# Reordering the expert stages so expert 0 overlaps the next expert, with matching changes to weight-stream slots, block scratch and beats, plus a regrouped score bias matmul

A Trainium2 kernel in Tile, reviewed for correctness before it was run.

## The reference

~~~python
import math
import jax
import jax.numpy as jnp
from jax import lax
import numpy as np
D_MODEL = 1024
BATCH = 1
SEQ = 256
DEPTH = 2
N_A_LAYERS = DEPTH // 2
N_B_LAYERS = DEPTH - N_A_LAYERS
N_DENSE_FFN = (DEPTH + 1) // 2
N_MOE_FFN = DEPTH // 2
D_RNN = D_MODEL
RNN_BLOCKS = 8
RNN_BLOCK_W = D_RNN // RNN_BLOCKS
CONV_W = 4
LRU_C = 8.0
MEM_TOKENS = 256
MEM_HEADS = 4
MEM_HEAD_DIM = D_MODEL // 8
MEM_W = MEM_HEADS * MEM_HEAD_DIM
DIFF_HEADS = 8
DIFF_HEAD_DIM = D_MODEL // 16
DIFF_V_DIM = 2 * DIFF_HEAD_DIM
DIFF_QK_W = DIFF_HEADS * 2 * DIFF_HEAD_DIM
DIFF_V_W = DIFF_HEADS * DIFF_V_DIM
Q_BLOCK = 128
FFN_DIM = (7 * D_MODEL) // 2
N_EXPERTS = 8
TOP_K = 2
EXPERT_DIM = FFN_DIM
MOE_BLOCK = 256
LN_EPS = 1e-5
DEEPNORM_ALPHA = (2.0 * DEPTH) ** 0.25
DEEPNORM_BETA = (8.0 * DEPTH) ** -0.25
kernel_name = "yoco_rglru_diffattn_moe_deepnorm"
def layer_norm(x, g, b):
    xf = x.astype(jnp.float32)
    mu = jnp.mean(xf, -1, keepdims=True)
    var = jnp.mean(jnp.square(xf - mu), -1, keepdims=True)
    return ((xf - mu) * lax.rsqrt(var + LN_EPS) * g + b).astype(x.dtype)
def rms_norm(x, g):
    xf = x.astype(jnp.float32)
    return (xf * lax.rsqrt(jnp.mean(jnp.square(xf), -1, keepdims=True) + LN_EPS) * g).astype(x.dtype)
def memory_attention(q, mem, w_mem_kv):
    B, T, _ = q.shape
    kv = mem @ w_mem_kv
    k = kv[..., :MEM_W].reshape(B, -1, MEM_HEADS, MEM_HEAD_DIM)
    v = kv[..., MEM_W:].reshape(B, -1, MEM_HEADS, MEM_HEAD_DIM)
    qh = q.reshape(B, T, MEM_HEADS, MEM_HEAD_DIM)
    s = jnp.einsum('bthd,bmhd->bhtm', qh, k).astype(jnp.float32) * (MEM_HEAD_DIM ** -0.5)
    p = jax.nn.softmax(s, axis=-1).astype(v.dtype)
    o = jnp.einsum('bhtm,bmhd->bthd', p, v)
    return o.reshape(B, T, MEM_W)
def causal_depthwise_conv(u, w, b):
    out = lax.conv_general_dilated(
        u, w[:, None, :], window_strides=(1,), padding=[(CONV_W - 1, 0)],
        dimension_numbers=('NWC', 'WIO', 'NWC'), feature_group_count=u.shape[-1])
    return out + b
def rg_lru(u, w_r, b_r, w_i, b_i, lam):
    B, T, C = u.shape
    ub = u.reshape(B, T, RNN_BLOCKS, RNN_BLOCK_W)
    r = jax.nn.sigmoid(jnp.einsum('btnc,ncd->btnd', ub, w_r).reshape(B, T, C) + b_r)
    i = jax.nn.sigmoid(jnp.einsum('btnc,ncd->btnd', ub, w_i).reshape(B, T, C) + b_i)
    log_a = -LRU_C * r.astype(jnp.float32) * jax.nn.softplus(-lam.astype(jnp.float32))
    a = jnp.exp(log_a)
    mult = jnp.sqrt(-jnp.expm1(2.0 * log_a))
    mult = jnp.where((jnp.arange(T) == 0)[None, :, None], 1.0, mult)
    bx = mult * (i * u).astype(jnp.float32)
    def combine(left, right):
        a_l, b_l = left
        a_r, b_r2 = right
        return a_r * a_l, a_r * b_l + b_r2
    _, h = lax.associative_scan(combine, (a, bx), axis=1)
    return h.astype(u.dtype)
def recurrent_mixer(h, mem, w_in, conv_w, conv_b, w_r, b_r, w_i, b_i, lam, w_out, w_mem_kv):
    z = h @ w_in
    gate = jax.nn.gelu(z[..., :D_RNN])
    rec = causal_depthwise_conv(z[..., D_RNN:2 * D_RNN], conv_w, conv_b)
    rnn_out = rg_lru(rec, w_r, b_r, w_i, b_i, lam) * gate
    mem_out = memory_attention(z[..., 2 * D_RNN:], mem, w_mem_kv)
    return jnp.concatenate([rnn_out, mem_out], axis=-1) @ w_out
def differential_attention(q, k, v, lam_vecs, subln_g, lam_init):
    B, T = q.shape[0], q.shape[1]
    lv = lam_vecs.astype(jnp.float32)
    lam = jnp.exp(jnp.sum(lv[0] * lv[1])) - jnp.exp(jnp.sum(lv[2] * lv[3])) + lam_init
    slopes = jnp.exp2(-8.0 * (jnp.arange(DIFF_HEADS, dtype=jnp.float32) + 1.0) / DIFF_HEADS)
    pos = jnp.arange(T, dtype=jnp.float32)
    scale = DIFF_HEAD_DIM ** -0.5
    outs = []
    for start in range(0, T, Q_BLOCK):
        end = start + Q_BLOCK
        s = jnp.einsum('bqhcd,bkhcd->bhcqk', q[:, start:end], k[:, :end]).astype(jnp.float32) * scale
        dist = pos[start:end, None] - pos[None, :end]
        s = s - slopes[None, :, None, None, None] * dist
        s = jnp.where(dist >= 0, s, -jnp.inf)
        p = jax.nn.softmax(s, axis=-1)
        wgt = (p[:, :, 0] - lam * p[:, :, 1]).astype(v.dtype)
        outs.append(jnp.einsum('bhqk,bkhe->bqhe', wgt, v[:, :end]))
    o = jnp.concatenate(outs, axis=1)
    o = rms_norm(o, subln_g) * (1.0 - lam_init)
    return o.reshape(B, T, DIFF_V_W)
def diff_mixer(h, mem, k_sh, v_sh, w_q, lam_vecs, subln_g, w_out, w_mem_kv, lam_init):
    B, T, _ = h.shape
    q = h @ w_q
    q_diff = q[..., :DIFF_QK_W].reshape(B, T, DIFF_HEADS, 2, DIFF_HEAD_DIM)
    attn = differential_attention(q_diff, k_sh, v_sh, lam_vecs, subln_g, lam_init)
    mem_out = memory_attention(q[..., DIFF_QK_W:], mem, w_mem_kv)
    return jnp.concatenate([attn, mem_out], axis=-1) @ w_out
def swiglu(h, w13, w2):
    gu = h @ w13
    f = w2.shape[0]
    return (jax.nn.silu(gu[..., :f]) * gu[..., f:]) @ w2
def moe_swiglu(h, w_router, w13, w2):
    B, T, D = h.shape
    xt = h.reshape(-1, D)
    n_tok = xt.shape[0]
    logits = (xt @ w_router).astype(jnp.float32)
    top_v, top_e = lax.top_k(logits, TOP_K)
    gates = jax.nn.softmax(top_v, axis=-1)
    flat_e = top_e.reshape(-1)
    order = jnp.argsort(flat_e)
    sorted_e = flat_e[order]
    sorted_tok = order // TOP_K
    sorted_gate = gates.reshape(-1)[order].astype(xt.dtype)
    counts = jnp.bincount(flat_e, length=N_EXPERTS)
    padded = (counts + MOE_BLOCK - 1) // MOE_BLOCK * MOE_BLOCK
    start = jnp.cumsum(counts) - counts
    pstart = jnp.cumsum(padded) - padded
    dest = pstart[sorted_e] + jnp.arange(n_tok * TOP_K) - start[sorted_e]
    n_rows = n_tok * TOP_K + N_EXPERTS * MOE_BLOCK
    n_blocks = n_rows // MOE_BLOCK
    buf = jnp.zeros((n_rows, D), xt.dtype).at[dest].set(xt[sorted_tok])
    block_e = jnp.searchsorted(jnp.cumsum(padded), jnp.arange(n_blocks) * MOE_BLOCK, side='right')
    block_e = jnp.minimum(block_e, N_EXPERTS - 1)
    def expert_block(args):
        xb, e = args
        gu = xb @ w13[e]
        return (jax.nn.silu(gu[:, :EXPERT_DIM]) * gu[:, EXPERT_DIM:]) @ w2[e]
    yb = lax.map(expert_block, (buf.reshape(n_blocks, MOE_BLOCK, D), block_e))
    y_sorted = yb.reshape(n_rows, D)[dest] * sorted_gate[:, None]
    y = jax.ops.segment_sum(y_sorted, sorted_tok, num_segments=n_tok)
    return y.reshape(B, T, D)
def setup_inputs(seed: int = 0) -> dict:
    key = jax.random.key(seed)
    ks = jax.random.split(key, 32)
    D = D_MODEL
    def nrm(k, shape, scale):
        return jax.random.normal(k, shape, jnp.float32) * scale
    a_pow_c = jax.random.uniform(ks[9], (N_A_LAYERS, D_RNN), jnp.float32, 0.9, 0.999)
    a_base = a_pow_c ** (1.0 / LRU_C)
    a_lambda = jnp.log(a_base) - jnp.log1p(-a_base)
    return {
        "x": nrm(ks[0], (BATCH, SEQ, D), 1.0),
        "mem": nrm(ks[1], (BATCH, MEM_TOKENS, D), 1.0),
        "a_w_in": nrm(ks[2], (N_A_LAYERS, D, 2 * D_RNN + MEM_W), D ** -0.5),
        "a_conv_w": nrm(ks[3], (N_A_LAYERS, CONV_W, D_RNN), CONV_W ** -0.5),
        "a_conv_b": nrm(ks[4], (N_A_LAYERS, D_RNN), 0.01),
        "a_w_rgate": nrm(ks[5], (N_A_LAYERS, RNN_BLOCKS, RNN_BLOCK_W, RNN_BLOCK_W), RNN_BLOCK_W ** -0.5),
        "a_b_rgate": nrm(ks[6], (N_A_LAYERS, D_RNN), 0.1),
        "a_w_igate": nrm(ks[7], (N_A_LAYERS, RNN_BLOCKS, RNN_BLOCK_W, RNN_BLOCK_W), RNN_BLOCK_W ** -0.5),
        "a_b_igate": nrm(ks[8], (N_A_LAYERS, D_RNN), 0.1),
        "a_lambda": a_lambda,
        "a_w_out": nrm(ks[10], (N_A_LAYERS, D_RNN + MEM_W, D), (D_RNN + MEM_W) ** -0.5 * DEEPNORM_BETA),
        "w_kv_shared": nrm(ks[11], (D, DIFF_QK_W + DIFF_V_W), D ** -0.5),
        "b_w_q": nrm(ks[12], (N_B_LAYERS, D, DIFF_QK_W + MEM_W), D ** -0.5),
        "b_lambda": nrm(ks[13], (N_B_LAYERS, 4, DIFF_HEAD_DIM), 0.1),
        "b_subln_g": 1.0 + nrm(ks[14], (N_B_LAYERS, DIFF_V_DIM), 0.02),
        "b_w_out": nrm(ks[15], (N_B_LAYERS, DIFF_V_W + MEM_W, D), (DIFF_V_W + MEM_W) ** -0.5 * DEEPNORM_BETA),
        "mem_w_kv": nrm(ks[16], (DEPTH, D, 2 * MEM_W), D ** -0.5),
        "ffn_w13": nrm(ks[17], (N_DENSE_FFN, D, 2 * FFN_DIM), D ** -0.5),
        "ffn_w2": nrm(ks[18], (N_DENSE_FFN, FFN_DIM, D), FFN_DIM ** -0.5 * DEEPNORM_BETA),
        "moe_router": nrm(ks[19], (N_MOE_FFN, D, N_EXPERTS), D ** -0.5),
        "moe_w13": nrm(ks[20], (N_MOE_FFN, N_EXPERTS, D, 2 * EXPERT_DIM), D ** -0.5),
        "moe_w2": nrm(ks[21], (N_MOE_FFN, N_EXPERTS, EXPERT_DIM, D), EXPERT_DIM ** -0.5 * DEEPNORM_BETA),
        "ln_g": 1.0 + nrm(ks[22], (DEPTH, 2, D), 0.02),
        "ln_b": nrm(ks[23], (DEPTH, 2, D), 0.01),
    }
def reference(x, mem, a_w_in, a_conv_w, a_conv_b, a_w_rgate, a_b_rgate, a_w_igate, a_b_igate,
              a_lambda, a_w_out, w_kv_shared, b_w_q, b_lambda, b_subln_g, b_w_out, mem_w_kv,
              ffn_w13, ffn_w2, moe_router, moe_w13, moe_w2, ln_g, ln_b):
    h = x
    B, T, _ = x.shape
    k_sh = None
    v_sh = None
    for layer in range(DEPTH):
        if layer < N_A_LAYERS:
            i = layer
            y = recurrent_mixer(h, mem, a_w_in[i], a_conv_w[i], a_conv_b[i], a_w_rgate[i], a_b_rgate[i],
                                a_w_igate[i], a_b_igate[i], a_lambda[i], a_w_out[i], mem_w_kv[layer])
        else:
            j = layer - N_A_LAYERS
            if j == 0:
                kv = h @ w_kv_shared
                k_sh = kv[..., :DIFF_QK_W].reshape(B, T, DIFF_HEADS, 2, DIFF_HEAD_DIM)
                v_sh = kv[..., DIFF_QK_W:].reshape(B, T, DIFF_HEADS, DIFF_V_DIM)
            lam_init = 0.8 - 0.6 * math.exp(-0.3 * layer)
            y = diff_mixer(h, mem, k_sh, v_sh, b_w_q[j], b_lambda[j], b_subln_g[j], b_w_out[j],
                           mem_w_kv[layer], lam_init)
        h = layer_norm(DEEPNORM_ALPHA * h + y, ln_g[layer, 0], ln_b[layer, 0])
        if layer % 2 == 0:
            y = swiglu(h, ffn_w13[layer // 2], ffn_w2[layer // 2])
        else:
            y = moe_swiglu(h, moe_router[layer // 2], moe_w13[layer // 2], moe_w2[layer // 2])
        h = layer_norm(DEEPNORM_ALPHA * h + y, ln_g[layer, 1], ln_b[layer, 1])
    return h
_drawn_inputs = setup_inputs
def setup_inputs(seed=0):
    import zlib
    import numpy as np
    out = dict(_drawn_inputs(seed))
    spreads = {}
    factors = {'a_conv_b': 5.069,
     'a_b_rgate': 8.0,
     'a_b_igate': 8.0,
     'b_lambda': 8.0,
     'b_subln_g': 21.014}
    for name, (base, spread) in spreads.items():
        noise = np.random.default_rng([zlib.crc32(name.encode()), seed]).standard_normal(out[name].shape)
        drawn = base * np.exp(spread * noise) if base else spread * noise
        out[name] = jnp.asarray(drawn.astype(out[name].dtype))
    for name, factor in factors.items():
        out[name] = (out[name] * factor).astype(out[name].dtype)
    return out
~~~

## The kernel before

This version passed the check below.

Parts that the change does not touch are left out, as marked.

~~~python
import math
from collections import deque
from contextlib import ExitStack
import concourse.bass as bass
import concourse.tile as tile
from concourse import mybir
from concourse.bass import ds
from concourse._compat import with_exitstack
F32 = mybir.dt.float32
F32R = mybir.dt.float32r
BF16 = mybir.dt.bfloat16
I32 = mybir.dt.int32
AF = mybir.ActivationFunctionType
OP = mybir.AluOpType
AX = mybir.AxisListType
ET = mybir.EngineType
T = 256
D = 1024
KT = D // 128
FFN = 3584
NE = 8
ALPHA = 4.0 ** 0.25
EPS = 1e-5
LAM_INIT = 0.8 - 0.6 * math.exp(-0.3)
BIG = 1.0e6
NJ = FFN // 512
N_RAW = 4
N_PARTS = 5
N_EARLY = 4
class Stream:
    def __init__(self, nc, free, room):
        self.nc, self.free, self.room = nc, deque(free), deque(room)
        self.todo, self.loaded, self.ready, self.hold, self.retired = deque(), deque(), deque(), False, ()
    def add(self, ap, a, b, cols=False):
        self.todo.append((ap, a, b, cols))
    def add_plain(self, dst, src):
        self.todo.append((src, dst, None, None))
    def load(self):
        while self.todo and (self.todo[0][2] is None or self.free):
            ap, a, b, cols = self.todo.popleft()
            if b is None:
                self.nc.sync.dma_start(a, ap)
                continue
            slot = self.free.popleft()
            pool, name, again = slot
            v = pool.tile([128, 2048], F32, name=name)[:, :a * b].rearrange("p (a b) -> p a b", a=a)
            self.nc.sync.dma_start(v, ap() if callable(ap) else ap)
            halves = [v[:, :, h * b // 2:(h + 1) * b // 2] if cols else v[:, h * a // 2:(h + 1) * a // 2]
                      for h in range(2)] if a > 1 else [v]
            self.loaded.append((halves, slot))
    def split(self):
        nc = self.nc
        while self.room and not self.hold and (self.loaded or self.todo):
            self.load()
            halves, slot = self.loaded[0]
            src = halves.pop(0)
            if not halves:
                self.loaded.popleft()
                if slot[2] and slot not in self.retired:
                    self.free.append(slot)
            n, m = src.shape[1:]
            place = self.room.popleft()
            hi, lo = [place[0].tile([128, n, m], F32R, name=name) for name in place[1]]
            nc.scalar.activation(hi, src, AF.Copy)
            nc.vector.tensor_sub(lo, src, hi.bitcast(F32))
            self.ready.append((hi, lo, place))
            self.load()
    def take(self, n):
        self.split()
        got = [self.ready.popleft() for _ in range(n)]
        self.room += [place for _, _, place in got if place[2]]
        return [g[:2] for g in got]
    def get(self):
        return self.take(1)[0]
@with_exitstack
def trunk(ctx, tc, x, mem, a_w_in, a_conv_w, a_conv_b, a_w_rgate, a_b_rgate, a_w_igate, a_b_igate,
# ... lines 77 to 79 left out
    PE, ACT, DVE, POOL, SP = nc.tensor, nc.scalar, nc.vector, nc.gpsimd, nc.sync
    const = ctx.enter_context(tc.tile_pool(name="const", bufs=1))
    rawp = ctx.enter_context(tc.tile_pool(name="raw", bufs=N_RAW))
    parts = ctx.enter_context(tc.tile_pool(name="parts", bufs=N_PARTS))
    res = ctx.enter_context(tc.tile_pool(name="res", bufs=1))
    xr = ctx.enter_context(tc.tile_pool(name="xr", bufs=1))
    small = ctx.enter_context(tc.tile_pool(name="small", bufs=2))
    psum = ctx.enter_context(tc.tile_pool(name="psum", bufs=4, space=bass.MemoryType.PSUM))
    ctx.enter_context(tc.manual_schedule())
    def bank():
        return psum.tile([128, 512], F32, name="mm")
    turn_ = [0]
    def banks(which=None):
        turn_[0] ^= 1
        a = psum.tile([128, 1024], F32, name=f"acc{turn_[0] if which is None else which}", bufs=1)
        return [a[:, :512], a[:, 512:]]
    side, in_turn = deque(), [1]
    def tick(n=1):
        for _ in range(n):
            while side:
                g = side.popleft()
                try:
                    next(g)
                    side.append(g) if in_turn else side.appendleft(g)
                    break
                except StopIteration:
                    pass
    def drain(g=None):
        if g is None:
            while side:
                tick()
        else:
            for _ in g:
                pass
    def wslice(w, r0, nk, c0, nco):
        return w[r0:r0 + nk * 128, c0:c0 + nco].rearrange("(k p) f -> p k f", p=128)
    PLACE = {0: [(0, 0, 64)], 1: [(1, 0, 128), (1, 128, 64)], 5: [(5, 0, 64)], 6: [(6, 0, 64)], 7: [(7, 0, 64)]}
    for p in range(2, 5):
        PLACE[p] = [(p, 0, 128)]
    ids = {}
    def stages(p):
        for j in range(NJ + 1):
# ... lines 122 to 124 left out
            if j:
                yield (p, "w", j - 1)
    def chain(*places):
        out_ = []
        for p in places:
            s_ = list(stages(p))
            out_ = out_[:-1] + s_[:2] + out_[-1:] + s_[2:] if out_ else s_
        return out_
    def merge(a, b):
        out_, i = [], 0
        for n, x_ in enumerate(a):
            out_.append(x_)
            k = (n + 1) * len(b) // len(a)
            out_ += b[i:k]
            i = k
        return out_
    def join(a, b):
        return a[:-1] + b[:2] + a[-1:] + b[2:]
    moe_seq = join(chain(0, 2, 3), merge(chain(1), chain(7, 6, 5)))
    moe_seq = join(moe_seq, chain(4))
    assert moe_seq[-5] == (4, "w", NJ - 3)
    moe_seq.insert(-2, moe_seq.pop(-5))
    def expert_id(p):
        if p not in ids:
            ids[p] = nc.values_load(
                ord_i[0:1, p - 1:p], engines=[ET.SP], min_val=0, max_val=NE - 1,
                skip_runtime_bounds_check_because="one of the numbers 1 to 7, taken by a permutation")
        return ids[p]
    def stage_loads(seq):
        def rows_(w, p, r0, nk, c0, n):
            if p == 0:
                return wslice(w[0, 0], r0, nk, c0, n)
            return lambda: w[0, ds(expert_id(p), 1), r0:r0 + nk * 128, c0:c0 + n].rearrange(
                "o (k p) f -> p (o k) f", p=128)
        for p, kind, j in seq:
            for k in range(2):
# ... lines 161 to 163 left out
                elif kind == "w":
                    yield rows_(moe_w2, p, j * 512 + k * 256, 2, 0, D), 2, D
                else:
                    yield rows_(moe_w13, p, k * 512, 4, j * 512 + (FFN if kind == "u" else 0), 512), 4, 512
    gl = res.tile([128, KT, T], F32, name="h0")
    x_t = res.tile([128, 2, D], F32, name="h1")
    for t in range(2):
        SP.dma_start(x_t[:, t], x[0, t * 128:(t + 1) * 128, :])
    def stream():
        return Stream(nc, [(rawp, "raw", True)] * N_RAW, [(parts, ("w_hi", "w_lo"), True)] * N_PARTS)
    st = stream()
    def add_w(w, c0, n):
# ... lines 176 to 185 left out
    add_w(w_in, 0, 2)
    st.late = len(st.todo)
    add_w(w_in, 512, 2)
    add_w(w_in, 2048, 2)
# ... lines 190 to 211 left out
    jp = const.tile([128, 128], I32, name="jp")
    POOL.iota(jp, pattern=[[1, 128]], base=0, channel_multiplier=-1)
    rt = const.tile([128, KT, NE], F32, name="rt")
    POOL.dma_start(rt, moe_router[0].rearrange("(k p) e -> p k e", p=128))
    ident = const.tile([128, 128], F32, name="ident")
    DVE.tensor_scalar(ident, jp, 0.0, None, op0=OP.is_equal)
    before = const.tile([128, 128], BF16, name="before")
    DVE.tensor_scalar(before, jp, 0.0, None, op0=OP.is_gt)
    ones = const.tile([128, 128], BF16, name="ones")
    DVE.memset(ones, 1.0)
    slots = const.tile([128, 320], F32, name="slots")
    POOL.iota(slots, pattern=[[1, 320]], base=0, channel_multiplier=0, allow_small_or_imprecise_dtypes=True)
    b_rt = const.tile([128, NE], F32, name="b_rt")
    halves = const.tile([128, 8], F32, name="halves")
# ... lines 226 to 230 left out
    def transpose_split(src, hi, lo, t):
        for h in range(2):
            p = bank().rearrange("p (k c) -> p k c", k=4)
            for k in range(4):
                PE.transpose(p[:, k], src[:, (4 * h + k) * 128:(4 * h + k + 1) * 128], ident)
            c = slice(t * 128, (t + 1) * 128)
            ACT.activation(hi[:, 4 * h:4 * h + 4, c], p, AF.Copy)
            DVE.tensor_sub(lo[:, 4 * h:4 * h + 4, c], p, hi[:, 4 * h:4 * h + 4, c].bitcast(F32))
# ... lines 239 to 281 left out
    def ln_head(r, gb):
        stats = small.tile([128, 2, 6], F32, name="stats")
        for h in range(2):
            DVE.bn_stats(stats[:, h], r[:, h * 512:(h + 1) * 512])
        mv = small.tile([128, 2], F32, name="mv")
        DVE.bn_aggr(mv, stats)
        var = small.tile([128, 1], F32, name="var")
        DVE.tensor_scalar(var, mv[:, 1:2], EPS, None, op0=OP.add)
        rstd = small.tile([128, 1], F32, name="rstd", bufs=3)
# ... lines 291 to 307 left out
    act = pa.enter_context(tc.tile_pool(name="act", bufs=1))
    x_hi = xr.tile([128, KT, T], F32R, name="x_hi")
    x_lo = xr.tile([128, KT, T], F32R, name="x_lo")
    vec = act.tile([128, 73], F32, name="vec")
    k1 = act.tile([128, 4, T], F32, name="k1")
    v1 = act.tile([128, 2, 512], F32, name="v1")
    def mem_attention(at, nb, turned, q, k, v, go, kept):
# ... lines 315 to 317 left out
        def scores(h0):
            pair[h0] = banks()
            mx[h0] = at.tile([128, 2, 2], F32, name="mx")
# ... lines 321 to 328 left out
        def expo(h0):
            p[h0] = at.tile([128, D], F32, name="mem_t", bufs=nb).rearrange("p (i t m) -> p i t m", i=2, t=2)
            sm[h0] = at.tile([128, 2, 2], F32, name="sm")
# ... lines 332 to 386 left out
    mp = memp.enter_context(tc.tile_pool(name="memp", bufs=1))
    mem_hi = mp.tile([128, KT, T], F32R, name="mem_hi")
    mem_lo = mp.tile([128, KT, T], F32R, name="mem_lo")
    catp = ExitStack()
    cp = catp.enter_context(tc.tile_pool(name="cat", bufs=1))
    cat_hi = cp.tile([128, 12, T], F32R, name="cat_hi")
    cat_lo = cp.tile([128, 12, T], F32R, name="cat_lo")
    l0 = ExitStack()
    lp = l0.enter_context(tc.tile_pool(name="l0", bufs=1))
    lt = l0.enter_context(tc.tile_pool(name="l0t", bufs=2))
    rows = lp.tile([73, 128], F32, name="rows")
# ... lines 398 to 405 left out
    w_ri = lp.tile([128, 2, 8, 128], F32, name="w_ri")
    mem_t = [lt.tile([128, D], F32, name="mem_t") for _ in range(2)]
# ... lines 408 to 423 left out
    sp8 = lp.tile([128, 8], F32, name="sp8")
    nsp8 = lp.tile([128, 8], F32, name="nsp8")
    q0 = lp.tile([128, 4, T], F32, name="q0")
# ... lines 427 to 430 left out
    def softplus():
        lam = vec[:, 56:64]
        m, e, d, s, s2, q = (lp.tile([128, 8], F32, name=f"sp{i}") for i in range(6))
# ... lines 434 to 455 left out
    def rnn_half(n0, zp):
        u = lp.tile([128, 4, T], F32, name="u")
        ga = lp.tile([128, 4, T], F32, name="ga")
        gi = lp.tile([128, 4, T], F32, name="gi")
# ... lines 460 to 474 left out
        def decay(k):
# ... lines 476 to 478 left out
            a2 = lt.tile([128, T], F32, name="a2")
# ... lines 480 to 513 left out
    def rec_half(half):
        zp = lp.tile([128, 4, T + 3], F32, name="zp")
# ... lines 516 to 544 left out
    ma = mem_attention(lt, 2, [lp.tile([128, 1024], F32, name=f"pts{i}") for i in range(2)], q0, k1, v1, lambda: bool(got_v), kept)
# ... lines 546 to 569 left out
    h1 = res.tile([128, 2, D], F32, name="h0")
    for t, r, gb in w_out(lambda: load_gb(lp.tile([128, 2, D], F32, name="w_ri"), 0, 0),
                          (0, 1, 2, 3, 8, 9, 10, 11, 4, 5, 6, 7), {8: ma, 4: r1}, x_t,
                          lambda: lt.tile([128, D], F32, name="mem_t"),
# ... lines 574 to 584 left out
    dp = dn.enter_context(tc.tile_pool(name="dn", bufs=2))
    lnp = dn.enter_context(tc.tile_pool(name="ln1", bufs=2))
    dp1 = dn.enter_context(tc.tile_pool(name="dn1", bufs=1))
    gb = load_gb(dp1.tile([128, 2, D], F32, name="gb"), 0, 1)
    acc = [banks() for _ in range(2)]
    hid = {}
    def swiglu_pair(j, i):
        if i == 0:
            hid[j] = (dp.tile([128, 4, T], F32R, name="h_hi"), dp.tile([128, 4, T], F32R, name="h_lo"))
        g = w_piece(x_hi, x_lo)
        s = dp.tile([128, 2, T], F32, name="s")
# ... lines 596 to 598 left out
        a, b = hid[j]
        c = slice(2 * i, 2 * i + 2)
        ACT.activation(a[:, c], s, AF.Copy)
        DVE.tensor_sub(b[:, c], s, a[:, c].bitcast(F32))
    for j in range(NJ):
        for i in range(2):
            swiglu_pair(j, i)
            if j:
                for k in (2 * i, 2 * i + 1):
                    rows_part(acc, st.get(), *hid[j - 1], k, (0, 1), j == 1 and k == 0, False)
    st.room += [(dp1, (f"w_hi{i}", f"w_lo{i}"), False) for i in range(3)]
    w = st.take(4)
    st.hold = True
    h2 = res.tile([128, 2, D], F32, name="h1")
    for t in range(2):
        for k in range(4):
            rows_part(acc, w[k], *hid[NJ - 1], k, (t,), False, k == 3)
        r = residual(lnp.tile([128, D], F32, name="r"), acc[t], h1[:, t])
        ln_rows(r, gb, h2[:, t])
# ... lines 618 to 624 left out
    cp = catp.enter_context(tc.tile_pool(name="cat1", bufs=1))
    cat_hi = cp.tile([128, 12, T], F32R, name="cat_hi")
    cat_lo = cp.tile([128, 12, T], F32R, name="cat_lo")
    l1 = ExitStack()
    lp = l1.enter_context(tc.tile_pool(name="l1", bufs=1))
    l1t = ExitStack()
    lt = l1t.enter_context(tc.tile_pool(name="l1t", bufs=2))
    kd = lp.tile([128, 8, T], F32, name="kd")
    qd = lp.tile([128, 8, T], F32, name="qd")
    vd = lp.tile([128, 2, D], F32, name="vd")
    q1 = lp.tile([128, 4, T], F32, name="q1")
    wt = lp.tile([128, 8, 384], F32, name="wt")
# ... lines 637 to 641 left out
    dist = lp.tile([128, 384], BF16, name="dist")
    DVE.tensor_add(dist, nd, mask)
    tilt = lp.tile([128, 8, 128], BF16, name="tilt")
    for h in range(8):
        DVE.tensor_scalar(tilt[:, h], ident, 2.0 ** (2 - h), None, op0=OP.mult)
    lv = lp.tile([128, 4, 64], F32, name="lv")
    POOL.dma_start(lv.rearrange("p a b -> p (a b)"),
                   b_lambda[0].rearrange("a b -> (a b)")[None, :].to_broadcast([128, 256]))
    nlam = lp.tile([128, 1], F32, name="nlam")
    gsub = lp.tile([128, 1], F32, name="gsub")
    def lam():
        t2 = lp.tile([128, 2, 64], F32, name="t2")
        DVE.tensor_mul(t2, lv[:, 0:4:2], lv[:, 1:4:2])
        s2 = lp.tile([128, 2], F32, name="s2")
# ... lines 656 to 660 left out
        p = bank()[:, :NE]
        for k in range(KT):
            PE.matmul(p, lhsT=vec[:, 65 + k:66 + k].to_broadcast([128, 128]), rhs=rt[:, k], start=k == 0, stop=k == KT - 1)
        DVE.tensor_copy(b_rt, p)
    EX, SM = {}, {}
    SPAN = (slice(0, 128), slice(128, 384))
    def diff_scores(h):
        b = PB[h] = banks()
        for c in range(2):
            r = slice(c * 64, (c + 1) * 64)
            for t in range(2):
                PE.matmul(b[c][:, SPAN[t]], lhsT=tilt[:, h], rhs=dist[:, SPAN[t]], start=True, stop=False)
                PE.matmul(b[c][:, SPAN[t]], lhsT=qd[r, h, t * 128:(t + 1) * 128], rhs=kd[r, h, :128 * (t + 1)],
                          start=False, stop=True)
    MX, PB = {}, {}
    def diff_max(h):
        mx = MX[h] = lt.tile([128, 2, 2], F32, name="mx2")
        for c in range(2):
            for t in range(2):
                DVE.tensor_reduce(mx[:, t, c:c + 1], PB[h][c][:, SPAN[t]], axis=AX.X, op=OP.max)
        DVE.tensor_scalar(mx, mx, -(64.0 ** -0.5), None, op0=OP.mult)
    def diff_exp(h):
        mx, b = MX[h], PB[h]
        s = EX[h] = lt.tile([128, D], F32, name="mem_t", bufs=4)[:, :768].rearrange("p (c k) -> p c k", c=2)
        sm = SM[h] = lt.tile([128, 2, 2], F32, name="sm2")
        for t in range(2):
            for c in range(2):
                ACT.activation(s[:, c, SPAN[t]], b[c][:, SPAN[t]], AF.Exp, bias=mx[:, t, c:c + 1], scale=64.0 ** -0.5,
                               accum_out=sm[:, t, c:c + 1])
    def diff_weights(h):
# ... lines 691 to 693 left out
        for t in range(2):
            ks = SPAN[t]
            DVE.tensor_scalar(s[:, 0, ks], s[:, 0, ks], sm[:, t, 0:1], None, op0=OP.mult)
            DVE.scalar_tensor_tensor(s[:, 0, ks], s[:, 1, ks], sm[:, t, 1:2], s[:, 0, ks], op0=OP.mult, op1=OP.add)
# ... lines 698 to 702 left out
    def diff_softmax():
        lam()
        for n in range(11):
            while n < 8 and len(q_done) <= n // 2:
                yield
            if n >= 3:
# ... lines 709 to 721 left out
    def diff_out(h0):
# ... lines 723 to 725 left out
        def turn(t, sq):
# ... lines 727 to 729 left out
            og = lt.tile([128, 4, 128], F32, name="og", bufs=1)
            ACT.activation(og, p, AF.Copy, scale=gsub)
            c = slice(t * 128, (t + 1) * 128)
            ACT.activation(cat_hi[:, h0:h0 + 4, c], og, AF.Copy)
            DVE.tensor_sub(cat_lo[:, h0:h0 + 4, c], og, cat_hi[:, h0:h0 + 4, c].bitcast(F32))
        for t in range(2):
            o = bank()
            for i in range(4):
                h = h0 + i
                f = slice(i * 128, (i + 1) * 128)
                e = slice(h * 128, (h + 1) * 128)
                if t == 0:
                    PE.matmul(o[:, f], lhsT=wt[:, h, 0:128], rhs=vd[:, 0, e], start=True, stop=True)
                else:
                    PE.matmul(o[:, f], lhsT=wt[:, h, 128:256], rhs=vd[:, 0, e], start=True, stop=False)
                    PE.matmul(o[:, f], lhsT=wt[:, h, 256:384], rhs=vd[:, 1, e], start=False, stop=True)
            sq = lt.tile([128, 4, 128], F32, name="sq")
            ACT.activation(sq, o.rearrange("p (i e) -> p i e", i=4), AF.Square)
            ms = lt.tile([128, 4], F32, name="ms")
# ... lines 749 to 778 left out
    for c in range(2):
# ... lines 780 to 786 left out
        tick()
    st.free += [(xr, "x_hi", True), (xr, "x_lo", True)]
    for item in stage_loads(moe_seq):
        st.add(*item)
    rr = lp.tile([128, 2, D], F32, name="qd")
    rr = [rr[:, t] for t in range(2)]
    h3 = res.tile([128, 2, D], F32, name="h0")
    ahead = []
    for t, r, gb in w_out(lambda: load_gb(lp.tile([128, 2, D], F32, name="kd"), 1, 0),
# ... lines 796 to 801 left out
    hp = ctx.enter_context(tc.tile_pool(name="hp", bufs=1, side="right"))
    st.free += [(hp, "h3_hi", False), (hp, "h3_lo", False)]
    st.load()
    hT = lp.tile([128, 2, KT, 128], F32, name="vd")
# ... lines 806 to 816 left out
            ln_tail(*ahead[1], gb, h3[:, 1])
    l1.close()
    catp.close()
    pa.close()
    mo = ctx.enter_context(tc.tile_pool(name="mo", bufs=1))
    mw = ctx.enter_context(tc.tile_pool(name="mw", bufs=2))
    late = {}
    def mt():
        if "mt" not in late:
            assert not any(slot in early for _, slot in st.loaded) and not any(slot in early for slot in st.free)
            ep.close()
            late["mt"] = ctx.enter_context(tc.tile_pool(name="mt", bufs=2))
        return late["mt"]
    st.hold = False
    st.free.append((res, "h1", True))
    ep = ExitStack()
    rp = ep.enter_context(tc.tile_pool(name="early", bufs=1))
    early = [(rp, f"e{i}", True) for i in range(N_EARLY)]
    st.free += early
    st.load()
    S = lambda n, *shape: mo.tile([128, *shape], F32, name=n)
    lg = S("lg", 2, 8)
    for t in range(2):
        DVE.scalar_tensor_tensor(lg[:, t], lgp[:, t], ahead[t][1], b_rt, op0=OP.mult, op1=OP.add)
    i8 = slots[:, None, 0:8].to_broadcast([128, 2, 8])
    bc = lambda a: a[:, :, None].to_broadcast([128, 2, 8])
    m, oh = [], []
# ... lines 844 to 858 left out
    mb = mo.tile([128, 2, 8], BF16, name="mb")
    DVE.tensor_add(mb, oh[0], oh[1])
    ct = bank()
    PE.matmul(ct[:, 0:8], lhsT=before, rhs=mb[:, 0], start=True, stop=True)
    PE.matmul(ct[:, 8:16], lhsT=ones, rhs=mb[:, 0], start=True, stop=False)
    PE.matmul(ct[:, 8:16], lhsT=before, rhs=mb[:, 1], start=False, stop=True)
    for t in range(2):
        PE.matmul(ct[:, 16:24], lhsT=ones, rhs=mb[:, t], start=t == 0, stop=t == 1)
# ... lines 867 to 871 left out
    disp = mo.tile([128, 2, 7, 128], F32R, name="disp")
    GROUP = ([(0, 0, 64)], [(1, 0, 128)], [(1, 128, 64), (7, 0, 64)], [(6, 0, 64), (5, 0, 64)],
             [(2, 0, 128)], [(3, 0, 128)], [(4, 0, 128)])
    where = {b: (g, 64 * i) for g, bs in enumerate(GROUP) for i, b in enumerate(bs)}
    def dispatch(b, rank=rank):
        p, base, n = b
        g, c = where[b]
        for t in range(2):
            DVE.tensor_scalar(disp[:, t, g, c:c + n], slots[:, base:base + n], rank[:, t, p:p + 1], None,
                              op0=OP.is_equal)
    dispatch((0, 0, 64), val)
    ord_i = mo.tile([1, NE - 1], I32, name="ord_i")
    cs_i = mo.tile([1, NE + 1], I32, name="cs_i")
    fold = mo.tile([128, 64], F32, name="fold")
# ... lines 886 to 888 left out
    def plan():
# ... lines 890 to 896 left out
        q = NE - 1
        e7 = slots[:, 1:NE]
        key = S("key", q)
        DVE.scalar_tensor_tensor(key, cnt[:, 1:], 8.0, e7, op0=OP.mult, op1=OP.subtract)
# ... lines 901 to 907 left out
        DVE.tensor_tensor(sel, pos[:, None, :].to_broadcast([128, q, q]),
                          slots[:, 0:q, None].to_broadcast([128, q, q]), op=OP.is_equal)
        yield
        ordr = S("ordr", q)
# ... lines 912 to 958 left out
        h3_parts.extend(hp.tile([128, 2, D], F32R, name=f"h3_{s}") for s in ("hi", "lo"))
# ... lines 960 to 963 left out
            yield
        for t in range(2):
            ACT.activation(y[:, t], h3[:, t], AF.Copy, scale=ALPHA)
            yield
    class Block:
        def __init__(self, b):
            self.key, (self.place, self.base, self.n) = b, b
            self.group, self.col = where[b]
            self.wide = self.n == 128
            self.bank = int(self.place in (5, 6, 7))
            self.h, self.ready = {}, False
        def room(self, shape, dtype, name):
            if b_first is self:
                pool, name, bufs = mw, {"xs": "xg_hi", "gs": "sg", "us": "sg", "sh": "hd_hi", "hs": "hd_lo"}[name], None
            else:
                pool, bufs = mt(), {"xs": 3, "hs": 4}.get(name)
            return pool.tile(shape, dtype, name=name, **({"bufs": bufs} if bufs else {}))
    quick, slow, beat = deque(), deque(), [0]
    def step(q):
        while q:
            try:
                next(q[0])
                return
            except StopIteration:
                q.popleft()
    def beat_():
        beat[0] += 1
        step(quick)
        if beat[0] % 2:
            step(slow)
    def gather_first(b):
        b.x = b.room([128, KT, 128], F32R, "xs")
        for k0, n in ((0, 2), (2, 2), (4, 4)):
            p = bank()[:, :n * 64].rearrange("p (k c) -> p k c", k=n)
            for k in range(n):
                f = slice((k0 + k) * 128, (k0 + k + 1) * 128)
                for t in range(2):
                    PE.matmul(p[:, k], lhsT=h3[:, t, f], rhs=disp[:, t, b.group, 0:64].bitcast(F32),
# ... lines 1002 to 1004 left out
            DVE.tensor_sub(lo, p, hi.bitcast(F32))
    def gather(g0, wide, blocks):
        yield from gather_(g0, wide, blocks)
        for b in blocks:
            b.ready = True
    def gather_(g0, wide, blocks):
        for b in blocks:
            if b.wide:
                b.x = [mw.tile([128, KT, 128], F32R, name=f"xg_{s}") for s in ("hi", "lo")]
            else:
                b.x = b.room([128, KT, 128], F32R, "xs")
        ng = 1 if wide else 2
        for k2 in range(KT // 2):
            for s, src in enumerate(h3_parts):
                p = bank()[:, :ng * 256].rearrange("p (k g c) -> p k g c", k=2, g=ng)
                for k in range(2):
                    f = slice((2 * k2 + k) * 128, (2 * k2 + k + 1) * 128)
                    for t in range(2):
                        PE.matmul(p[:, k], lhsT=src[:, t, f], rhs=disp[:, t, g0:g0 + ng], start=t == 0, stop=t == 1)
                for b in blocks:
                    i = p[:, :, b.group - g0, b.col:b.col + b.n]
                    o = b.x[s][:, 2 * k2:2 * k2 + 2] if b.wide else b.x[:, 2 * k2:2 * k2 + 2, s * 64:(s + 1) * 64]
                    ACT.activation(o, i, AF.Copy)
                yield
    def project(o, b, w, kts, w_hi, w_lo, first, last):
        for i, kt in enumerate(kts):
            a, z = first and i == 0, last and i == len(kts) - 1
            for h in range(len(o)):
                f = slice(h * 512, (h + 1) * 512)
                if b.wide:
                    mm3(o[h], w[0][:, kt], w[1][:, kt], w_hi[:, i, f], w_lo[:, i, f], a, z)
                else:
                    PE.matmul(o[h], lhsT=w[:, kt], rhs=w_hi[:, i, f], start=a, stop=False)
                    PE.matmul(o[h], lhsT=w[:, kt], rhs=w_lo[:, i, f], start=False, stop=z)
    def hidden(b, j):
        yield
        if b.wide:
# ... lines 1042 to 1044 left out
            for i in range(4):
                PE.transpose(p[:, i], b.sg[:, i * 128:(i + 1) * 128], ident)
            hd = [mt().tile([128, 4, 128], F32R, name="hs", bufs=4) if (b.place, j) == (4, NJ - 1) else
                  mw.tile([128, 4, 128], F32R, name=f"hd_{s}") for s in ("hi", "lo")]
            hi, lo = hd
        else:
            h = b.room([128, 4, 64], F32, "sh")
            for src in (b.gs, b.us):
                p = bank()[:, :256].rearrange("p (i c) -> p i c", i=4)
                for i in range(4):
                    PE.matmul(p[:, i], lhsT=src[:, i * 128:(i + 1) * 128], rhs=fold, start=True, stop=True)
                if src is b.gs:
                    ACT.activation(h, p, AF.Silu)
                else:
                    DVE.tensor_mul(h, h, p)
                yield
            hd = b.room([128, 4, 128], F32R, "hs")
            hi, lo, p = hd[:, :, 0:64], hd[:, :, 64:], h
        ACT.activation(hi, p, AF.Copy)
        DVE.tensor_sub(lo, p, hi.bitcast(F32))
        b.h[j] = hd
    def back(b, pool, dtype=F32R, name="dt", bufs=1):
# ... lines 1067 to 1071 left out
        dt = pool.tile([128, T], dtype, name=name, bufs=bufs)
        ACT.activation(dt, pt, AF.Copy)
        return dt
    def onto_y(b, t, h, o):
        f = slice(h * 512, (h + 1) * 512)
        DVE.scalar_tensor_tensor(y[:, t, f], o, gate[:, t, b.place:b.place + 1], y[:, t, f], op0=OP.mult, op1=OP.add)
    def finish(b):
        dt = back(b, mw)
        yield
        for h in range(2):
            a = b.ys[:, h * 512:(h + 1) * 512]
            y_hi = mw.tile([128, 512], F32R, name="y_hi", bufs=1)
            y_lo = mw.tile([128, 512], F32R, name="y_lo", bufs=1)
# ... lines 1085 to 1088 left out
            for t in range(2):
                o = bank()
                c = slice(t * 128, (t + 1) * 128)
                PE.matmul(o, lhsT=dt[:, c], rhs=y_hi, start=True, stop=False)
                PE.matmul(o, lhsT=dt[:, c], rhs=y_lo, start=False, stop=True)
                onto_y(b, t, h, o)
                yield
    def run_stage(blocks, kind, j, s):
        if kind == "w":
            while any(j not in b.h for b in blocks):
                step(quick)
            for b in blocks:
                b.apart = b is not blocks[0]
                if b.apart:
                    b.acc = [bank(), bank()]
                elif j == 0:
                    b.acc = banks(b.bank)
            for k in range(4):
                w_hi, w_lo = s.get()
                for b in blocks:
                    project(b.acc, b, b.h[j], (k,), w_hi, w_lo, k == 0 and (b.apart or j == 0),
                            k == 3 and (b.apart or j == NJ - 1))
                beat_()
            for b in blocks:
                if b is last and j == NJ - 1:
                    return
                if j == 0 and b.apart or j == NJ - 1 and not b.apart:
                    b.ys = (mt() if b.apart or b.bank else mw).tile(
                        [128, D], F32, name="ys1" if b.apart else f"ys{b.bank * 2}", bufs=1)
                for h in range(2):
                    f = slice(h * 512, (h + 1) * 512)
                    if j and b.apart:
                        DVE.tensor_add(b.ys[:, f], b.ys[:, f], b.acc[h])
                    elif b.apart or j == NJ - 1:
                        ACT.activation(b.ys[:, f], b.acc[h], AF.Copy)
                if j == NJ - 1:
                    slow.append(finish(b))
            return
        o = [bank() for _ in blocks]
        for k in range(4):
            w_hi, w_lo = s.get()
            for b, p in zip(blocks, o):
                project([p], b, b.x, (2 * k, 2 * k + 1), w_hi, w_lo, k == 0, k == 3)
            beat_()
        for b, p in zip(blocks, o):
            if kind == "g":
                if b.wide:
                    b.sg = mw.tile([128, 512], F32, name="sg")
                    ACT.activation(b.sg, p, AF.Silu)
                else:
                    b.gs = b.room([128, 512], F32, "gs")
                    ACT.activation(b.gs, p, AF.Copy)
            else:
                if b.wide:
                    DVE.tensor_mul(b.sg, b.sg, p)
                else:
                    b.us = b.room([128, 512], F32, "us")
                    ACT.activation(b.us, p, AF.Copy)
                quick.append(hidden(b, j))
    def run_experts(seq, blocks, s, hooks):
        for n, (p, kind, j) in enumerate(seq):
            for f in hooks.get((p, kind, j), ()):
                f()
            run_stage(blocks[p], kind, j, s)
    blocks = {p: [Block(b) for b in bs] for p, bs in PLACE.items()}
    last, = blocks[4]
    last.bank = 1
    b_first, = blocks[0]
    gather_first(b_first)
    st.split()
    def ask(*a):
        return lambda: slow.append(gather(*a))
    def wait_slow():
        while slow:
            step(slow)
    def gathered(*bs):
        def wait():
            while not all(b.ready for b in bs):
                step(slow)
        return wait
    gb = []
    rows = []
    def late_rows():
        for name, v in (("gs", ln_g), ("us", ln_b)):
            for h in range(2):
                rows.append(mt().tile([128, 512], F32, name=name)[0:1])
                POOL.dma_start(rows[-1], v[1, 1:2, h * 512:(h + 1) * 512])
    def late_gb():
        def spread():
            gb.extend(mt().tile([128, D], F32, name="xs", bufs=3) for _ in range(2))
            for i, row in enumerate(rows):
                p = bank()
                PE.matmul(p, lhsT=slots[0:1, 1:2].to_broadcast([1, 128]), rhs=row, start=True, stop=True)
                yield
                ACT.activation(gb[i // 2][:, i % 2 * 512:(i % 2 + 1) * 512], p, AF.Copy)
        slow.append(spread())
    def retire():
        st.retired = early
        for slot in early:
            if slot in st.free:
                st.free.remove(slot)
    hooks = {
        (0, "u", 3): [ask(4, True, blocks[2])],
        (2, "g", 0): [gathered(*blocks[2])],
        (2, "u", 1): [ask(5, True, blocks[3])],
        (3, "g", 0): [gathered(*blocks[3])],
        (3, "g", 2): [retire],
        (3, "u", 2): [ask(1, True, blocks[1][:1])],
        (3, "u", 5): [ask(2, False, [blocks[1][1], blocks[7][0], blocks[6][0]])],
        (1, "g", 0): [gathered(*blocks[1], *blocks[6], *blocks[7])],
        (6, "u", 0): [ask(2, False, blocks[5])],
        (5, "g", 0): [gathered(*blocks[5])],
        (5, "u", 3): [ask(6, True, blocks[4])],
        (4, "g", 0): [gathered(*blocks[4]), late_rows],
        (4, "g", 3): [late_gb],
        (4, "u", NJ - 1): [wait_slow, lambda: setattr(last, "dt", back(last, mt(), F32, "sh", 2))],
    }
    slow.append(plan())
    run_experts(moe_seq, blocks, st, hooks)
    wait_slow()
    more = nc.values_load(cs_i[0:1, NE:NE + 1], min_val=0, max_val=2 * T,
                          skip_runtime_bounds_check_because="a count of at most 256 tokens")
    with tc.If(more > 0):
        rooms = {p: sum(b[2] for b in bs) for p, bs in PLACE.items()}
        most = {p: T if p < 2 else 2 * T // p for p in PLACE}
        for p, base in ((p, base) for p in PLACE for base in range(rooms[p], most[p], 128)):
            c = nc.values_load(cs_i[0:1, p:p + 1], min_val=0, max_val=2 * T,
                               skip_runtime_bounds_check_because="a count of at most 256 tokens")
            with tc.If(c > base - rooms[p]):
# ... lines 1218 to 1221 left out
                b.bank = 0
                for _ in gather(0, True, [b]):
                    pass
                ids.clear()
                seq = chain(p)
                s2 = stream()
                for item in stage_loads(seq):
# ... lines 1229 to 1231 left out
                wait_slow()
    fs = [slice(h * 512, (h + 1) * 512) for h in range(2)]
    ys = [mt().tile([128, 512], F32, name=n) for n in ("gs", "us")]
    ACT.activation(ys[0], last.acc[0], AF.Copy)
# ... lines 1236 to 1244 left out
    def rstd(var):
        r = small.tile([128, 1], F32, name="rstd", bufs=3)
        POOL.tensor_tensor(r, var, halves[:, 0:1], op=OP.pow)
        return r
    stats = small.tile([128, 2, 6], F32, name="stats")
    for h in range(2):
        DVE.bn_stats(stats[:, h], y[:, 0, fs[h]])
    mv = [small.tile([128, 2], F32, name="mv") for _ in range(2)]
    DVE.bn_aggr(mv[0], stats)
    var = [small.tile([128, 1], F32, name="var") for _ in range(2)]
    DVE.tensor_scalar(var[0], mv[0][:, 1:2], EPS, None, op0=OP.add)
    dev = [rstd(var[0])]
    scrap = mt().tile([128, D], F32, name="xs", bufs=3)
    less = small.tile([128, 1], F32, name="rstd", bufs=3)
# ... lines 1259 to 1270 left out
_INS = ["x", "mem", "a_w_in", "a_conv_w", "a_conv_b", "a_w_rgate", "a_b_rgate", "a_w_igate", "a_b_igate",
        "a_lambda", "a_w_out", "w_kv_shared", "b_w_q", "b_lambda", "b_subln_g", "b_w_out", "mem_w_kv",
        "ffn_w13", "ffn_w2", "moe_router", "moe_w13", "moe_w2", "ln_g", "ln_b"]
def kernel(**inputs):
    import numpy as _np
    import concourse.bacc as _bacc
    from concourse.bass_utils import run_bass_kernel_spmd as _run
    nc = _bacc.Bacc("TRN2", target_bir_lowering=False, num_devices=1)
    arrays, args = {}, []
    for name in _INS:
        a = _np.ascontiguousarray(inputs[name])
        arrays[f"in_{name}"] = a
        args.append(nc.dram_tensor(f"in_{name}", a.shape, mybir.dt.from_np(a.dtype), kind="ExternalInput").ap())
    args.append(nc.dram_tensor("out_0", (1, T, D), F32, kind="ExternalOutput").ap())
    with tile.TileContext(nc) as tc:
        trunk(tc, *args)
    r = _run(nc, [arrays], core_ids=[0])
    return r.results[0]["out_0"]
~~~

## The change

The first seven stages of expert 0 run alone. The rest of expert 0 is interleaved with the place-2 expert, so that weight traffic and small-block work overlap better. Routing and the place-2 gather advance on every beat of the head but its last. Early raw buffers become single-use, so their space passes to the `mt` pool as soon as they drain, and expert 0 moves to the second accumulator pair. In the differential attention, one 384-column bias matmul per component replaces two smaller ones.

~~~diff
--- before.py
+++ after.py
@@ -29,9 +29,9 @@
 N_EARLY = 4
 class Stream:
     def __init__(self, nc, free, room):
         self.nc, self.free, self.room = nc, deque(free), deque(room)
-        self.todo, self.loaded, self.ready, self.hold, self.retired = deque(), deque(), deque(), False, ()
+        self.todo, self.loaded, self.ready, self.hold = deque(), deque(), deque(), False
     def add(self, ap, a, b, cols=False):
         self.todo.append((ap, a, b, cols))
     def add_plain(self, dst, src):
         self.todo.append((src, dst, None, None))
@@ -47,17 +47,19 @@
             self.nc.sync.dma_start(v, ap() if callable(ap) else ap)
             halves = [v[:, :, h * b // 2:(h + 1) * b // 2] if cols else v[:, h * a // 2:(h + 1) * a // 2]
                       for h in range(2)] if a > 1 else [v]
             self.loaded.append((halves, slot))
+    def uses(self, slots):
+        return any(slot in slots for slot in list(self.free) + [slot for _, slot in self.loaded])
     def split(self):
         nc = self.nc
         while self.room and not self.hold and (self.loaded or self.todo):
             self.load()
             halves, slot = self.loaded[0]
             src = halves.pop(0)
             if not halves:
                 self.loaded.popleft()
-                if slot[2] and slot not in self.retired:
+                if slot[2]:
                     self.free.append(slot)
             n, m = src.shape[1:]
             place = self.room.popleft()
             hi, lo = [place[0].tile([128, n, m], F32R, name=name) for name in place[1]]
@@ -139,9 +141,11 @@
             i = k
         return out_
     def join(a, b):
         return a[:-1] + b[:2] + a[-1:] + b[2:]
-    moe_seq = join(chain(0, 2, 3), merge(chain(1), chain(7, 6, 5)))
+    head = 7
+    moe_seq = chain(0)[:head] + merge(chain(2), chain(0)[head:])
+    moe_seq = join(join(moe_seq, chain(3)), merge(chain(1), chain(7, 6, 5)))
     moe_seq = join(moe_seq, chain(4))
     assert moe_seq[-5] == (4, "w", NJ - 3)
     moe_seq.insert(-2, moe_seq.pop(-5))
     def expert_id(p):
@@ -666,13 +670,14 @@
     SPAN = (slice(0, 128), slice(128, 384))
     def diff_scores(h):
         b = PB[h] = banks()
         for c in range(2):
-            r = slice(c * 64, (c + 1) * 64)
-            for t in range(2):
-                PE.matmul(b[c][:, SPAN[t]], lhsT=tilt[:, h], rhs=dist[:, SPAN[t]], start=True, stop=False)
+            PE.matmul(b[c][:, :384], lhsT=tilt[:, h], rhs=dist, start=True, stop=False)
+        for t in range(2):
+            for c in range(2):
+                r = slice(c * 64, (c + 1) * 64)
                 PE.matmul(b[c][:, SPAN[t]], lhsT=qd[r, h, t * 128:(t + 1) * 128], rhs=kd[r, h, :128 * (t + 1)],
-                          start=False, stop=True)
+                          start=False, stop=t == 1)
     MX, PB = {}, {}
     def diff_max(h):
         mx = MX[h] = lt.tile([128, 2, 2], F32, name="mx2")
         for c in range(2):
@@ -822,17 +827,17 @@
     mw = ctx.enter_context(tc.tile_pool(name="mw", bufs=2))
     late = {}
     def mt():
         if "mt" not in late:
-            assert not any(slot in early for _, slot in st.loaded) and not any(slot in early for slot in st.free)
+            assert not st.uses(early)
             ep.close()
             late["mt"] = ctx.enter_context(tc.tile_pool(name="mt", bufs=2))
         return late["mt"]
     st.hold = False
     st.free.append((res, "h1", True))
     ep = ExitStack()
     rp = ep.enter_context(tc.tile_pool(name="early", bufs=1))
-    early = [(rp, f"e{i}", True) for i in range(N_EARLY)]
+    early = [(rp, f"e{i}", False) for i in range(N_EARLY)]
     st.free += early
     st.load()
     S = lambda n, *shape: mo.tile([128, *shape], F32, name=n)
     lg = S("lg", 2, 8)
@@ -969,16 +974,17 @@
         def __init__(self, b):
             self.key, (self.place, self.base, self.n) = b, b
             self.group, self.col = where[b]
             self.wide = self.n == 128
-            self.bank = int(self.place in (5, 6, 7))
+            self.bank = int(self.place in (0, 5, 6, 7))
             self.h, self.ready = {}, False
         def room(self, shape, dtype, name):
-            if b_first is self:
-                pool, name, bufs = mw, {"xs": "xg_hi", "gs": "sg", "us": "sg", "sh": "hd_hi", "hs": "hd_lo"}[name], None
+            if "mt" in late or not st.uses(early):
+                pool, bufs = mt(), {"xs": 3, "hs": 4}.get(name, 2)
             else:
-                pool, bufs = mt(), {"xs": 3, "hs": 4}.get(name)
-            return pool.tile(shape, dtype, name=name, **({"bufs": bufs} if bufs else {}))
+                pool, bufs = mw, 2
+                name = {"xs": "ys0", "gs": "sg", "us": "sg", "sh": "hd_hi", "hs": "hd_lo"}[name]
+            return pool.tile(shape, dtype, name=name, bufs=1 if name == "ys0" else bufs)
     quick, slow, beat = deque(), deque(), [0]
     def step(q):
         while q:
             try:
@@ -988,9 +994,9 @@
                 q.popleft()
     def beat_():
         beat[0] += 1
         step(quick)
-        if beat[0] % 2:
+        if beat[0] % 2 or beat[0] < 4 * head:
             step(slow)
     def gather_first(b):
         b.x = b.room([128, KT, 128], F32R, "xs")
         for k0, n in ((0, 2), (2, 2), (4, 4)):
@@ -1181,19 +1187,12 @@
                 PE.matmul(p, lhsT=slots[0:1, 1:2].to_broadcast([1, 128]), rhs=row, start=True, stop=True)
                 yield
                 ACT.activation(gb[i // 2][:, i % 2 * 512:(i % 2 + 1) * 512], p, AF.Copy)
         slow.append(spread())
-    def retire():
-        st.retired = early
-        for slot in early:
-            if slot in st.free:
-                st.free.remove(slot)
     hooks = {
-        (0, "u", 3): [ask(4, True, blocks[2])],
         (2, "g", 0): [gathered(*blocks[2])],
         (2, "u", 1): [ask(5, True, blocks[3])],
         (3, "g", 0): [gathered(*blocks[3])],
-        (3, "g", 2): [retire],
         (3, "u", 2): [ask(1, True, blocks[1][:1])],
         (3, "u", 5): [ask(2, False, [blocks[1][1], blocks[7][0], blocks[6][0]])],
         (1, "g", 0): [gathered(*blocks[1], *blocks[6], *blocks[7])],
         (6, "u", 0): [ask(2, False, blocks[5])],
@@ -1202,9 +1201,9 @@
         (4, "g", 0): [gathered(*blocks[4]), late_rows],
         (4, "g", 3): [late_gb],
         (4, "u", NJ - 1): [wait_slow, lambda: setattr(last, "dt", back(last, mt(), F32, "sh", 2))],
     }
-    slow.append(plan())
+    slow += [plan(), gather(4, True, blocks[2])]
     run_experts(moe_seq, blocks, st, hooks)
     wait_slow()
     more = nc.values_load(cs_i[0:1, NE:NE + 1], min_val=0, max_val=2 * T,
                           skip_runtime_bounds_check_because="a count of at most 256 tokens")
~~~

## The check

The check is the build for the chip, then a run in the instruction-level simulator with its race detector on. The run must end, and the outputs must be finite and agree with the reference within bounds. The ways it can end:

A. it passes
B. a data race: two accesses to the same memory (SBUF, PSUM or DRAM) that nothing orders, a PSUM bank conflict among them
C. a semaphore race: a wait that different increments can meet, or an increment or clear that is not ordered with a wait and can change what the wait sees
D. deadlock or hang: instructions wait on each other for ever, whether the build finds the cycle, the simulator stops, or the run times out
E. NaN or inf turns up in an output or on the way
F. wrong values: finite, but they differ from the reference by more than the check allows
G. a read of memory that was never written or still holds another tile's data, or an access out of bounds
H. the build refuses the kernel: no space, an operand or instruction that the hardware rules do not allow, or a check of the builder such as low-precision accumulation
I. the chip stops the program with an error

## The review, before the run

**Weight prefetch against the routing plan (least trusted).** `Stream.load` issues every load for which a slot is free. For places other than 0 it evaluates `ap()`, which calls `expert_id(p)` and emits `nc.values_load(ord_i[0:1, p - 1:p], ...)`. Nothing in `load` waits for `ord_i`. `ordr`, from which the order must come, is computed inside `plan()`, and that generator first advances at the first `beat_()` of `run_experts`.

- Position of the first dynamic load: `chain(0)[:head]` is g0, u0, g1, u1, w0, g2, u2, which is seven stages of two loads (indices 0 to 13). Index 14 is `(2, "g", 0)`, k=0. Previously that stage stood at position 20, so its first load was index 40.
- Slots: 4 raw, `x_hi`/`x_lo`, `h3_hi`/`h3_lo`, `h1` and 4 early make 13. The `st.load()` after `st.free += early` therefore reaches index 12.
- `st.split()` after `gather_first(b_first)`: `w_out` has returned its places, so with `N_PARTS = 5` the first five halves (0 to 4) are split by its end.
- Half 1 empties load 0, and its slot returns because `slot[2]` is true; index 13 loads. Half 3 empties load 1; index 14 loads and `expert_id(2)` runs.
- Loads 0 to 5 sit in raw and x slots, which recycle. The h3 slots are appended only after `w_out`.

So SP reads `ord_i` before `slow += [plan(), ...]` is even reached. A dependency tracker cannot order this read after a write that comes later in the code. The element is unwritten, and using it as an expert index would put the `moe_w13` DMA address out of range. `skip_runtime_bounds_check_because` removes the run-time guard on the loaded value. One slot fewer would not help: two gets free one more load, so the prefetch stays within a few beats of this point.

**`h3_hi`/`h3_lo` reuse.** `plan()` allocates `h3_parts` in the slots that hold loads 6 and 7. Half 15 is split around get 12. Plan now steps on every beat below 28, twice as fast as before. If too few yields precede the allocation and the hidden lines have no guard, the write would wait for a later split on the same engines. This is a deadlock risk that stays open.

**Early slots and `mt`.** Early slots are now `False`, so each serves one load. `room` tests `st.uses(early)` before `mt()`. `0w6` calls `mt()` for `ys2` much later, after the early loads (indices 9 to 12) are split. The assert holds.

**`ys0` as expert 0's input.** `b.x` takes the single `ys0` buffer in `mw`, 4 KiB in both uses. Its last read is `0u6`. The next tile of that tag is written at `2w6`, which the merge places later. Safe.

**Accumulators.** Expert 0 has bank 1, and places 2 and 3 have bank 0. `0w6` runs after `3u0` and before place 7 starts `acc1`. `2w6` is evacuated before `3w0` starts `acc0`. Safe.

**Score bias.** Each component has its own bank. One start matmul covers all 384 columns, then two disjoint accumulations follow. The Trainium skill, "PSUM — Partial Sum Buffer", says the starting matmul clears the bits of the whole bank and that the last flag has no observable effect. Moving `stop` to t=1 therefore leaves the sums unchanged. A builder that tracks open groups per column is a small risk. The c=0 and c=1 row halves write different banks. Safe.

**Shapes and numerics.** Scratch shapes and dtypes are as before, and expert 0's arithmetic is unchanged.

Chances: A 0.11, B 0.01, C 0.01, D 0.12, E 0.02, F 0.04, G 0.56, H 0.12, I 0.01.

Forecast: G

## The result

The version read memory that it had not written, or went out of bounds.

~~~text
RuntimeError: Attempt to read data for sbuf tensor ord_i_5631 (id: 640) accessed memory that's potentially conflicting with
  - v1_104 (line 317, id: 20)
~~~

## The repair

A later version passed the same check. Against the failing version:

~~~diff
--- before.py
+++ after.py
@@ -25,24 +25,27 @@
 BIG = 1.0e6
 NJ = FFN // 512
 N_RAW = 4
 N_PARTS = 5
 N_EARLY = 4
 class Stream:
     def __init__(self, nc, free, room):
         self.nc, self.free, self.room = nc, deque(free), deque(room)
         self.todo, self.loaded, self.ready, self.hold = deque(), deque(), deque(), False
+        self.known = False
     def add(self, ap, a, b, cols=False):
         self.todo.append((ap, a, b, cols))
     def add_plain(self, dst, src):
         self.todo.append((src, dst, None, None))
     def load(self):
         while self.todo and (self.todo[0][2] is None or self.free):
+            if callable(self.todo[0][0]) and not self.known:
+                return
             ap, a, b, cols = self.todo.popleft()
             if b is None:
                 self.nc.sync.dma_start(a, ap)
                 continue
             slot = self.free.popleft()
             pool, name, again = slot
             v = pool.tile([128, 2048], F32, name=name)[:, :a * b].rearrange("p (a b) -> p a b", a=a)
             self.nc.sync.dma_start(v, ap() if callable(ap) else ap)
             halves = [v[:, :, h * b // 2:(h + 1) * b // 2] if cols else v[:, h * a // 2:(h + 1) * a // 2]
@@ -911,18 +914,19 @@
         DVE.tensor_reduce(pos, cmp, axis=AX.X, op=OP.add)
         sel = S("sel", q, q)
         DVE.tensor_tensor(sel, pos[:, None, :].to_broadcast([128, q, q]),
                           slots[:, 0:q, None].to_broadcast([128, q, q]), op=OP.is_equal)
         yield
         ordr = S("ordr", q)
         POOL.tensor_mul(cmp, sel, e7[:, None, :].to_broadcast([128, q, q]))
         DVE.tensor_reduce(ordr, cmp, axis=AX.X, op=OP.add)
         POOL.tensor_copy(ord_i, ordr[0:1])
+        st.known = True
         yield
         tmp = S("tmp", 2, q, q)
         for t in range(2):
             POOL.tensor_tensor(tmp[:, t], sel, val[:, t, None, 1:].to_broadcast([128, q, q]), op=OP.mult)
         DVE.tensor_reduce(rank[:, :, 1:], tmp, axis=AX.X, op=OP.add)
         yield
         for bs in PLACE.values():
             for b in bs:
                 if b[0]:
@@ -1218,18 +1222,19 @@
                 where[key] = (0, 0)
                 dispatch(key)
                 b = Block(key)
                 b.bank = 0
                 for _ in gather(0, True, [b]):
                     pass
                 ids.clear()
                 seq = chain(p)
                 s2 = stream()
+                s2.known = True
                 for item in stage_loads(seq):
                     s2.add(*item)
                 for p_, kind, j in seq:
                     run_stage([b], kind, j, s2)
                 wait_slow()
     fs = [slice(h * 512, (h + 1) * 512) for h in range(2)]
     ys = [mt().tile([128, 512], F32, name=n) for n in ("gs", "us")]
     ACT.activation(ys[0], last.acc[0], AF.Copy)
     DVE.tensor_copy(ys[1], last.acc[1])
~~~

## Which parts matter

Each of these was run through the same check:

- only the part of the repair at lines 34 to 34 (from `def add(self, ap, a, b, cols=False):`) of the failing version: read memory that it had not written, or went out of bounds, as before
- only the part of the repair at lines 920 to 920 (from `yield`) of the failing version: read memory that it had not written, or went out of bounds, as before
- only the part of the repair at lines 1227 to 1227 (from `for item in stage_loads(seq):`) of the failing version: read memory that it had not written, or went out of bounds, as before
- the repair without its part at lines 40 to 40 (from `ap, a, b, cols = self.todo.popleft()`) of the failing version: read memory that it had not written, or went out of bounds, as before
- the repair without its part at lines 920 to 920 (from `yield`) of the failing version: was refused by the build ("IndexError: deque index out of range /   line 1138, in run_stage: w_hi, w_lo = s.get() /   line 79, in get: return self.take(1)[0]")
- the repair without its part at lines 1227 to 1227 (from `for item in stage_loads(seq):`) of the failing version: was refused by the build ("IndexError: deque index out of range /   line 1139, in run_stage: w_hi, w_lo = s.get() /   line 79, in get: return self.take(1)[0]")

## Why

**The fault.** The change moves the first load that needs a routed expert ahead of the point where the routing result exists. `Stream.load` issues a load whenever a slot is free. For a place other than 0, `ap()` calls `expert_id(p)`, which emits `nc.values_load(ord_i[0:1, p - 1:p], engines=[ET.SP], ...)`. Nothing in the failing version holds that call back until `ord_i` is written.

**The arithmetic.** Each stage counted here has two loads.

- Before the change, `(2, "g", 0)` stood at stage 20 of the sequence, so its first load was index 40.
- `chain(0)[:head]` with `head = 7` is g0, u0, g1, u1, w0, g2, u2. `merge` appends the first element of its first argument before any of its second, so `(2, "g", 0)` comes next. Its first load is now index 14.
- The slots are four raw, `x_hi`, `x_lo`, `h3_hi`, `h3_lo`, `h1` and four early, thirteen in all. On the visible lines, the `st.load()` after `st.free += early` reaches index 12.
- By the end of `st.split()` after `gather_first(b_first)` the five places hold the first five halves. The second of these halves empties load 0 and lets index 13 go. The fourth of these halves empties load 1 and lets index 14 go, which emits the `values_load`.

`slow += [plan(), gather(4, True, blocks[2])]` comes later in the code. `plan()` is first stepped in a `beat_()` after that, and only then reaches `POOL.tensor_copy(ord_i, ordr[0:1])`. The dependency tracker does not make a read that stands before the only write in the code wait for it.

A tile takes its slot at its first write, and `ord_i` had none. The bytes still counted as those of `v1`, a tile of the `act` pool opened earlier, so the simulator refused the read with `ord_i_5631` against `v1_104`.

The version before the change had no guard either. It passed because index 40 lay far enough behind `plan()`.

**The repair.** Its working line is the gate in `load`: `if callable(self.todo[0][0]) and not self.known: return`. Only loads of places other than 0 are callables. The flag `st.known = True` is set straight after the code that writes `ord_i`, so every `values_load` of `ord_i` is now emitted after that write. This cures the order rather than silencing the check.

The runs of parts agree.

- Without the gate, the old failure returns.
- With only the initial `self.known = False`, only the `plan()` line, or only the `s2` line, the old failure remains.
- Without `st.known = True`, the head's fourteen loads drain, the callable at the head of `todo` never goes, and `split()`, called by `s.get()`, indexes `self.loaded[0]` on an empty deque, which fits the message `deque index out of range`.
- Without `s2.known = True`, the overflow stream, whose loads for places above 0 are callables, starves in the same way. That line and the one in `plan()` are needed because of the gate; they do not remove the read.

The gate does not starve the main stream in the repaired version, which passed. With five places `split` runs five halves ahead, so by the same count the 25th get, the first of `(0, "u", 2)`, already needs index 14; the hook `(2, "g", 0): [gathered(*blocks[2])]` would come too late for it. `plan()` stands first in `slow` and is stepped on every beat before that get, so the flag can be set in time.

**Unconnected.** The score-bias matmul, `ys0`, the bank choice, `uses` and the single-use early slots are left unchanged by the repair, and the repaired version passed with them.

**Not settled.** The message names no reading instruction. The lines of `w_out` are left out, so the exact call that issued index 14 rests on counting. A smaller `head` or other slot counts were not run.

## On a chip

The fault would do harm on a chip, since the code emits the SP read before the write: SP would take leftover bytes as an expert number, `ids[p]` would keep that number, and the weight DMAs of place 2 would use it in their addresses. By the Trainium skill, "Debugging Trainium Hangs", a DMA to an invalid address can abort and hang the kernel; a number that happens to be in range could fetch the wrong expert's weights instead. Neither outcome was run.

## The review in hindsight

The review named the cause and chose the right letter. The deciding step was counting prefetch against code order: thirteen slots reach index 12, and then "Half 3 empties load 1; index 14 loads and `expert_id(2)` runs", before `plan()` is queued. It had first checked that "Nothing in `load` waits for `ord_i`", which ruled out a guard in that method.

One detail differs from the result. The review foresaw "The element is unwritten" and a weight address out of range. The checker stopped earlier, at the read itself, because the bytes still belonged to `v1`. A tile that takes its slot only at its first write, in a pool opened after `pa.close()`, would have told that.

The deadlock it left open on `h3_hi` and `h3_lo` did not occur. The repaired version keeps that reuse and passes. The lines that would have closed it are left out, so leaving it open was fair.

## What to carry to other kernels

When work is reordered behind a prefetching queue, count how far ahead the queue issues, in slots and in loads, and compare that with the point in the code where any run-time index is written. A version can pass only because the index load lay far down the queue; moving a stage forward uses up that distance. Tie the issue of such a load to the write of its index, and see that every stream sharing the gate opens it, since each stream left closed here ran out of loads.
